# A change to a kernel

A Trainium2 kernel in raw Bass. Each change is traced through the code before it is run; then its result is given, and at the end why.

## The inputs

From the reference program:

~~~python
D_MODEL = 1024
BATCH = 1
SEQ = 256
DEPTH = 2
N_A_LAYERS = DEPTH // 2
N_B_LAYERS = DEPTH - N_A_LAYERS
CHUNK = 128
GMLP_WIDTH = 2 * D_MODEL
GMLP_GROUPS = 16
GMLP_GROUP_DIM = GMLP_WIDTH // GMLP_GROUPS
N_HEADS = 16
HEAD_DIM = D_MODEL // N_HEADS
Q_BLOCK = 128
FFN_HIDDEN = -(-8 * D_MODEL // (3 * 256)) * 256
EPS = 1e-6
CHUNK_2 = 64
HEAD_DIM_2 = 64
ROPE_THETA = 10000.0
D_FF = 2816
DSA_Q_BLOCK = 32
A_HEADS = D_MODEL // (4 * HEAD_DIM_2)
A_VDIM = 2 * HEAD_DIM_2
B_HEADS = D_MODEL // (2 * HEAD_DIM_2)
IDX_HEADS = 8
IDX_DIM = 32
TOPK_MAX = 256
C_HEADS = D_MODEL // HEAD_DIM_2
C_LEFT_CHUNKS = 8
MAX_REL = 256
REL_TABLE = MAX_REL + CHUNK_2
MIX_WIDTH = A_HEADS * A_VDIM + B_HEADS * HEAD_DIM_2
EVEN_SIZES = (2 * A_HEADS * HEAD_DIM_2, 2 * A_HEADS * HEAD_DIM_2, A_HEADS * A_VDIM,
              B_HEADS * HEAD_DIM_2, B_HEADS * HEAD_DIM_2, B_HEADS * HEAD_DIM_2,
              IDX_HEADS * IDX_DIM, IDX_DIM, IDX_HEADS)
EVEN_PROJ = sum(EVEN_SIZES)
def setup_inputs(seed=0):
    out = dict(first_inputs(seed))
    for name, value in second_inputs(seed + 1).items():
        if name != "x":
            out[name + "_2"] = value
    return out
def setup_inputs(seed=0):
    import zlib
    import numpy as np
    out = dict(_drawn_inputs(seed))
    spreads = {}
    factors = {'a_b_in': 5.176,
     'a_ln_g': 4.747,
     'a_ln_b': 52.954,
     'kv_ada_b': 2.995,
     'k_norm_g': 4.038,
     'b_q_norm_g': 3.518,
     'even_subln_2': 60.931,
     'odd_rel_bias_2': 5.204,
     'norm_g_2': 2.816}
    for name, (base, spread) in spreads.items():
        noise = np.random.default_rng([zlib.crc32(name.encode()), seed]).standard_normal(out[name].shape)
        drawn = base * np.exp(spread * noise) if base else spread * noise
        out[name] = __import__('jax').numpy.asarray(drawn.astype(out[name].dtype))
    for name, factor in factors.items():
        out[name] = (out[name] * factor).astype(out[name].dtype)
    return out
~~~

## The kernel

This version passes the check below. Parts that the changes do not touch are left out, as marked.

~~~python
from contextlib import ExitStack
import numpy as np
import concourse.bass as bass
from concourse import mybir
F32 = mybir.dt.float32
F32R = mybir.dt.float32r
ALU = mybir.AluOpType
ACT = mybir.ActivationFunctionType
AX_X = mybir.AxisListType.X
D = 1024
T = 256
F = 2816
EPS = 1e-6
BIG = 3e38
GONE = -3.3e38
LAMBDA_INIT = 0.8 - 0.6
MAXC = 2048
NRAW, NW = 5, 3
def cols(c0, n=512):
    return [("w", c0, c0 + n)]
def projections():
    out = []
    def add(name, src, lead, kt, groups):
        out.append((name, kt, [[(src, lead, g)] if isinstance(g, list) else g for g in groups]))
    def split(c0, n):
        return [cols(c0 + 512 * i) for i in range(n)]
    def ffn(tag, gate, up, down, lead):
        (gs, g0), (us, u0) = gate, up
        groups = []
        for i in range(5):
            groups += [((gs, lead, cols(g0 + 512 * i)),), ((us, lead, cols(u0 + 512 * i)),)]
        groups.append(((gs, lead, cols(g0 + 2560, 256)), (us, lead, cols(u0 + 2560, 256))))
        add("gu" + tag, None, None, 8, groups)
        add("dn" + tag, down, lead, 22, split(0, 2))
# ... lines 35 to 56 left out
    return out
def width(parts):
    return sum(p[1] if p[0] == "zero" else p[2] - p[1] for _, _, g in parts for p in g)
def k_pieces(kt):
    n = -(-kt // 4)
    base, more = divmod(kt, n)
    out, at = [], 0
    for i in range(n):
        k = base + (i < more)
        out.append((at, k))
        at += k
    return out
def stream():
    main = []
    for name, kt, groups in projections():
        for gi, parts in enumerate(groups):
            parts = list(parts)
            for k0, k in k_pieces(kt) if width(parts) > 128 else [(0, kt)]:
                main.append(("mm", parts, k0, k, width(parts), (name, gi)))
    ada = []
    for c in range(24):
        ada.append(("ada", [("ada_w", (0,), cols(256 * c, 256))], 0, 8, 256, c))
    for c in range(12):
        ada.append(("ada", [("ada_w", (1,), cols(256 * c, 256))], 0, 8, 256, 24 + c))
        if c < 8:
            ada.append(("ada", [("kv_ada_w", (), cols(256 * c, 256))], 0, 8, 256, 48 + c))
    for c in range(12, 24):
        ada.append(("ada", [("ada_w", (1,), cols(256 * c, 256))], 0, 8, 256, 24 + c))
    items = ada[:8]
    ada = ada[8:]
    for i, m in enumerate(main):
        items.append(m)
        if i % 3 and ada:
            items.append(ada.pop(0))
    assert not ada
    out, off = [], 0
    for kind, parts, k0, k, n, tag in items:
        out.append((kind, off, parts, k0, k, n, tag))
        off += 128 * k * n
    return out, off
COLS = [("c", 8), ("ada_b", 96), ("kv_ada_b", 16), ("pre_mix_g", 16), ("post_mix_g", 16),
        ("pre_ffn_g", 16), ("post_ffn_g", 16), ("kv_norm_g", 8), ("a_b_u", 16), ("a_ln_g", 16),
        ("a_ln_b", 16), ("norm_g", 96), ("subln", 1), ("q_norm", 1), ("k_norm", 1), ("b_f", 1), ("lam", 4)]
COL, NCOL = {}, 0
# ... lines 101 to 103 left out
CSTS = [("ident", 128), ("ones", 128), ("bd64", 128), ("rot64", 128), ("rot32", 128), ("cos64", 256),
        ("sin64", 256), ("cos32", 256), ("sin32", 256), ("causal", 256), ("chunk", 256), ("tri", 128)]
CST, NCST = {}, 0
# ... lines 107 to 111 left out
    def rot(d):
        m = np.zeros((128, 128), np.float32)
        for i in range(128):
            low = i % d < d // 2
            m[i + d // 2 if low else i - d // 2, i] = -1.0 if low else 1.0
        return m
    def rope(d):
        inv = np.float32(10000.0) ** (-np.arange(0, d, 2, dtype=np.float32) / np.float32(d))
        ang = np.arange(T, dtype=np.float32)[None, :] * inv.astype(np.float32)[:, None]
        rows = p % (d // 2)
        return np.cos(ang).astype(np.float32)[rows], np.sin(ang).astype(np.float32)[rows]
# ... lines 123 to 131 left out
class Engine:
    def __init__(self, name, sem):
        self.name, self.sem = name, sem
        self.n = 0
        self.queue = []
        self.waited = {}
    def wait(self, tokens):
# ... lines 139 to 150 left out
        for s, v in need.items():
            if v > self.waited.get(s, 0):
                self.waited[s] = v
                self.queue.append(("wait", s, v))
    def op(self, fn, after=(), sig=True):
        self.wait(list(after))
        if not sig:
            self.queue.append(("op", fn, None, 0))
            return None
        self.n += 1
        self.queue.append(("op", fn, self.sem, 1))
        return (self.sem, self.n)
    def dma(self, fn, slot, after=()):
        self.wait(list(after))
        slot.count += 16
        self.queue.append(("op", fn, slot.sem, 16))
        return (slot.sem, slot.count)
    def play(self, eng):
        for x in self.queue:
            if x[0] == "wait":
                eng.wait_ge(x[1], x[2])
            else:
                ins = x[1](eng)
                if x[2] is not None:
                    ins.then_inc(x[2], x[3])
class Slot:
    def __init__(self, ap, sem=None):
        self.ap, self.sem, self.count, self.free = ap, sem, 0, []
class Ring:
    def __init__(self, slots):
        self.slots, self.i = slots, 0
    def take(self):
        s = self.slots[self.i % len(self.slots)]
        self.i += 1
        return s
def build(nc, w_d, col_d, cst_d, x_d, row_d, bs_d, ws_d, rel_d, out_d):
    ctx = ExitStack()
    with ctx:
        def sem(name):
            return ctx.enter_context(nc.semaphore(name))
        base = nc.sbuf_base
        total = (nc.sbuf_usable_end - base) // 32 * 32 - 32
        ctx.enter_context(nc.sbuf_tensor("arena", [128, total // 4], F32))
        base = (base + 31) // 32 * 32
        at = [0]
        def place(name, shape, dt, off):
            return nc.alloc_sbuf_tensor_at(name, shape, dt, offset=base + off)
        def area(nbytes):
            off = at[0]
            at[0] += (nbytes + 31) // 32 * 32
            assert at[0] <= total, (at[0], total)
            return off
        def sb(name, shape, dt=F32):
            n = 4
            for s in shape[1:]:
                n *= s
            return place(name, shape, dt, area(n))
        raw = [Slot(sb(f"raw{i}", [128, MAXC]), sem(f"s_raw{i}")) for i in range(NRAW)]
        whr = [Slot(sb(f"wh{i}", [128, MAXC], F32R)) for i in range(NW)]
        wlr = [Slot(sb(f"wl{i}", [128, MAXC], F32R)) for i in range(NW)]
        x = sb("x", [128, 8, T])
        hh = Slot(sb("hh", [128, 8, T], F32R))
        hl = Slot(sb("hl", [128, 8, T], F32R))
        ta = Ring([Slot(sb(f"ta{i}", [128, 4, T])) for i in range(2)])
        tb = Ring([Slot(sb(f"tb{i}", [128, 4, T])) for i in range(2)])
        big = area(2 * 22 * T * 4)
        hidh = Slot(place("hidh", [128, 22, T], F32R, big))
        hidl = Slot(place("hidl", [128, 22, T], F32R, big + 22 * T * 4))
        side = area(16384)
        cst = sb("cst", [128, NCST])
        col = sb("col", [128, NCOL])
        mod = sb("mod", [128, 112])
        cact = sb("cact", [128, 8])
        der = sb("der", [128, 10, 8])
        eps = sb("eps", [128, 1])
        red = Ring([Slot(sb(f"red{i}", [128, T])) for i in range(2)])
        rsq = sb("rsq", [128, T])
        rs = Slot(sb("rs", [128, T]))
        small = sb("small", [128, 64])
        def C(name):
            o, w = CST[name]
            return cst[:, o:o + w]
        def colat(name, i=0):
            return col[:, COL[name] + i:COL[name] + i + 1]
        ident, ones = C("ident"), C("ones")
        pst = [ctx.enter_context(nc.psum_tensor(f"pp{i}", [128, 2, 512], F32)) for i in range(4)]
        banks = [Slot(pst[i // 2][:, i % 2, :]) for i in range(8)]
        class Pair:
            def __init__(self, i):
                self.t = pst[i]
                self.b = (banks[2 * i], banks[2 * i + 1])
                self.tiles = self.t[:, :, :].rearrange("p b (m t) -> p (b m) t", t=T)
                self.rows = self.t[:, :, :]
            def free(self):
                return [self.b[0].free, self.b[1].free]
            def release(self, tok):
                self.b[0].free = [tok]
                self.b[1].free = [tok]
        pairs = Ring([Pair(0), Pair(1), Pair(2)])
        misc = Ring([banks[6], banks[7]])
        sp = Engine("sp", sem("s_sp"))
        act = Engine("act", sem("s_act"))
        dve = Engine("dve", sem("s_dve"))
        pe = Engine("pe", sem("s_pe"))
        pool = Engine("pool", sem("s_pool"))
        load_slot = {}
        def load(name, dst, src, after=()):
            s = Slot(None, sem("s_ld_" + name))
            load_slot[name] = pool.dma(lambda e: e.dma_start(dst, src), s, after)
            return load_slot[name]
        t_col = load("col", col[:, :], col_d)
        t_cst = load("cst", cst[:, :], cst_d)
        t_x = load("x", x[:, :, :], x_d.rearrange("(k p) t -> p k t", p=128))
        v = place("v", [128, 2, 2048], F32, big)
        wsT = place("wsT", [128, 16, 128], F32, big + 16384)
        bsb = place("bsb", [128, 16, 128], F32, big + 24576)
        binr = place("binr", [128, 2048], F32, big + 32768)
        t_ws = load("ws", wsT[:, :, :], ws_d.rearrange("s (g t) -> s g t", g=16))
        t_bin = load("bin", binr[:, :], row_d.partition_broadcast(128))
        t_bs = load("bs", bsb[:, :, :].rearrange("p g t -> p (g t)"), bs_d.partition_broadcast(128))
        t_eps = pool.op(lambda e: e.memset(eps[:, :], EPS))
        items, _ = stream()
        state = {"dma": 0, "prep": 0, "use": 0}
        landed, ready, freed = {}, {}, set()
        def start_loads(upto):
            while state["dma"] < min(upto, len(items)):
                i = state["dma"]
                if i >= NRAW and i - NRAW not in freed:
                    return
                kind, off, parts, k0, kt, n, tag = items[i]
                s = raw[i % NRAW]
                src = w_d[off:off + 128 * kt * n].rearrange("(p f) -> p f", p=128)
                landed[i] = sp.dma(lambda e, d=s.ap[:, 0:kt * n], src=src: e.dma_start(d, src), s, s.free)
                state["dma"] += 1
        mm_index = {}
        count = 0
        for i, it in enumerate(items):
            if it[0] == "mm":
                mm_index[i] = count
                count += 1
        def prepare(upto):
            while state["prep"] < min(upto, len(items)):
                i = state["prep"]
                kind, off, parts, k0, kt, n, tag = items[i]
                if kind == "mm":
                    s = raw[i % NRAW]
                    j = mm_index[i]
                    h, l = whr[j % NW], wlr[j % NW]
                    w = kt * n
                    th = act.op(lambda e, o=h.ap[:, 0:w], a=s.ap[:, 0:w]: e.activation(o, a, ACT.Copy),
                                [landed[i], h.free])
                    tl = dve.op(lambda e, o=l.ap[:, 0:w], a=s.ap[:, 0:w], b=h.ap[:, 0:w]:
                                e.tensor_tensor(o, a, b, ALU.subtract), [landed[i], th, l.free])
                    s.free = [th, tl]
                    ready[i] = (th, tl)
                    freed.add(i)
                    start_loads(i + NRAW + 1)
                state["prep"] += 1
        start_loads(NRAW)
        def mm(out, lhsT, rhs, start, stop, after=(), sig=False, **kw):
            return pe.op(lambda e: e.matmul(out, lhsT, rhs, start=start, stop=stop, skip_group_check=True, **kw),
                         after, sig)
        def transpose(out, in_, idn, after=(), sig=False):
            return pe.op(lambda e: e.transpose(out, in_, idn), after, sig)
        def activation(out, in_, func, after=(), **kw):
            return act.op(lambda e: e.activation(out, in_, func, **kw), after)
        def tt(out, a, b, op, after=()):
            return dve.op(lambda e: e.tensor_tensor(out, a, b, op), after)
        def stt(out, a, s, b, op0, op1, after=()):
            return dve.op(lambda e: e.scalar_tensor_tensor(out=out, in0=a, scalar=s, in1=b, op0=op0, op1=op1), after)
        def ts(out, a, s1, s2, op0, op1=None, after=()):
            if op1 is None:
                return dve.op(lambda e: e.tensor_scalar(out, a, s1, s2, op0), after)
            return dve.op(lambda e: e.tensor_scalar(out, a, s1, s2, op0, op1), after)
        t_cact = activation(cact[:, :], col[:, 0:8], ACT.Silu, [t_col])
        mod_tok = {}
        def ada_piece(i):
            kind, off, parts, k0, kt, n, c = items[i]
            s = raw[i % NRAW]
            w = s.ap[:, 0:2048].rearrange("p (k n) -> p k n", k=8)
            b = misc.take()
            for m in range(2):
                for k in range(8):
                    t = mm(b.ap[:, m:m + 1], w[:, k, m * 128:(m + 1) * 128], cact[:, k:k + 1], k == 0, k == 7,
                           [landed[i], t_cact, b.free] if m == 0 and k == 0 else (), sig=(m == 1 and k == 7))
            s.free = [t]
            freed.add(i)
            start_loads(i + NRAW + 1)
            bias = col[:, COL["ada_b"] + 2 * c:COL["ada_b"] + 2 * c + 2]
            b.free = [tt(mod[:, 2 * c:2 * c + 2], b.ap[:, 0:2], bias, ALU.add, [t])]
            mod_tok[c // 4] = b.free[0]
        def next_piece():
            while items[state["use"]][0] == "ada":
                i = state["use"]
                ada_piece(i)
                state["use"] += 1
                state["prep"] = max(state["prep"], state["use"])
            i = state["use"]
            j, seen = i, 0
            while j < len(items) and seen < 3:
                seen += items[j][0] == "mm"
                j += 1
            prepare(j)
            state["use"] += 1
            return i
        def group(name, gi, xh, xl, xtok, mode, pair=None):
            pair = pair or pairs.take()
            done = 0
            ktot = None
            while True:
                i = next_piece()
                kind, off, parts, k0, kt, n, tag = items[i]
                assert tag == (name, gi), (tag, name, gi)
                j = mm_index[i]
                last = i + 1 >= len(items) or all(
                    items[q][6] != tag or items[q][0] != "mm" for q in range(i + 1, min(i + 4, len(items))))
                wh = whr[j % NW].ap[:, 0:kt * n].rearrange("p (k n) -> p k n", k=kt)
                wl = wlr[j % NW].ap[:, 0:kt * n].rearrange("p (k n) -> p k n", k=kt)
                th, tl = ready[i]
                nm = n // 128 if mode == "T" else 2
                first = k0 == 0
                for m in range(nm):
                    if mode == "T":
                        out = pair.tiles[:, m, :]
                        fresh = first and m % 2 == 0
                    else:
                        out = pair.rows[:, m, 0:n]
                        fresh = first
                    for k in range(kt):
                        for q, xx in enumerate((xh, xl)):
                            a = [th, xtok[k0 + k][q]]
                            if first and k == 0 and q == 0:
                                a.append(pair.free())
                            xa = xx[:, k0 + k, :]
                            if mode == "T":
                                lh, rh = wh[:, k, m * 128:(m + 1) * 128], xa
                            else:
                                lh, rh = xa[:, m * 128:(m + 1) * 128], wh[:, k, :]
                            t = mm(out, lh, rh, fresh and k == 0 and q == 0, False, a,
                                   sig=(m == nm - 1 and k == kt - 1 and q == 1))
                whr[j % NW].free = [t, tl]
                for m in range(nm):
                    out = pair.tiles[:, m, :] if mode == "T" else pair.rows[:, m, 0:n]
                    for k in range(kt):
                        xa = xh[:, k0 + k, :]
                        if mode == "T":
                            lh, rh = wl[:, k, m * 128:(m + 1) * 128], xa
                        else:
                            lh, rh = xa[:, m * 128:(m + 1) * 128], wl[:, k, :]
                        t = mm(out, lh, rh, False, last and k == kt - 1, [tl],
                               sig=(m == nm - 1 and k == kt - 1))
                wlr[j % NW].free = [t]
                if last:
                    return pair, t
        def split(dsth, dstl, src, after, waitfree=()):
            th = activation(dsth, src, ACT.Copy, [after, waitfree])
            tl = tt(dstl, src, dsth, ALU.subtract, [th, after])
            return th, tl
        def stats(parts, n_feat):
            b = misc.take()
            for i, (src, toks) in enumerate(parts):
                a, r = ta.take(), red.take()
                t = activation(a.ap[:, :, :], src, ACT.Square, [toks, a.free])
                t = dve.op(lambda e, o=r.ap[:, :], s=a.ap[:, :, :].rearrange("p k t -> p t k"):
                           e.tensor_reduce(o, s, AX_X, ALU.add), [t, r.free])
                a.free = [t]
                tm = mm(b.ap[:, 0:T], ones, r.ap[:, :], i == 0, i == len(parts) - 1,
                        [t, t_cst, b.free if i == 0 else None], sig=True)
                r.free = [tm]
            t = activation(rsq[:, :], b.ap[:, 0:T], ACT.Sqrt, [tm, t_eps, state.get("rsq")],
                           bias=eps[:, 0:1], scale=1.0 / n_feat)
            b.free = [t]
            t = dve.op(lambda e: e.reciprocal(rs.ap[:, :], rsq[:, :]), [t, rs.free])
            state["rsq"] = t
            return t
        def bc4(ap, n=4):
            return ap.unsqueeze(1).to_broadcast([128, n, ap.shape[-1]])
        x_tok = [t_x, t_x]
        def make_h(acols, bcols, t_rs, after):
            toks = []
            last = None
            for m in range(8):
                if m % 4 == 0:
                    s = tb.take()
                o = s.ap[:, m % 4, :]
                t = stt(o, x[:, m, :], acols[:, m:m + 1], rs.ap[:, :], ALU.mult, ALU.mult,
                        [x_tok[m // 4], t_rs, after, s.free if m % 4 == 0 else None])
                if bcols is None:
                    th = activation(hh.ap[:, m, :], o, ACT.Copy, [t, hh.free])
                    tl = tt(hl.ap[:, m, :], o, hh.ap[:, m, :], ALU.subtract, [th, hl.free])
                else:
                    th = activation(hh.ap[:, m, :], o, ACT.Identity, [t, hh.free, after], bias=bcols[:, m:m + 1])
                    tl = stt(hl.ap[:, m, :], o, bcols[:, m:m + 1], hh.ap[:, m, :], ALU.add, ALU.subtract,
                             [th, hl.free])
                toks.append((th, tl))
                if m % 4 == 3:
                    s.free = [tl]
            rs.free = [tl]
            return toks
        def residual(outs, scols, after):
            t_rs = stats([(p.tiles[:, :, :], [t]) for p, t in outs], D)
            for half, (p, t0) in enumerate(outs):
                s = tb.take()
                for m in range(4):
                    t = stt(s.ap[:, m, :], p.tiles[:, m, :], scols[:, 4 * half + m:4 * half + m + 1], rs.ap[:, :],
                            ALU.mult, ALU.mult, [t0, t_rs, after, s.free if m == 0 else None])
                p.release(t)
                xa = x[:, 4 * half:4 * half + 4, :]
                t = tt(xa, xa, s.ap[:, :, :], ALU.add, [t, x_tok])
                s.free = [t]
                x_tok[half] = t
            rs.free = [t]
        def x_stats():
            return stats([(x[:, 4 * i:4 * i + 4, :], [x_tok[i]]) for i in range(2)], D)
        def both(name, xh, xl, xtok, mode="T"):
            return [group(name, g, xh, xl, xtok, mode) for g in range(2)]
        def modcols(sec):
            return mod[:, 8 * sec:8 * sec + 8]
        def pcols(name, i):
            return col[:, COL[name] + 8 * i:COL[name] + 8 * i + 8]
        ndr = [0]
        def scaled(gains, sec, add_one):
            o = der[:, ndr[0] % 10, :]
            ndr[0] += 1
            t = stt(o, modcols(sec), 1.0 if add_one else 0.0, gains, ALU.add, ALU.mult, [mod_tok[sec], t_col])
            return o, t
        def swiglu(tag, toks):
            name = "gu" + tag
            ht = []
            hidh.free, hidl.free = [hidh.free], [hidl.free]
            for i in range(6):
                nt = 4 if i < 5 else 2
                if i < 5:
                    pg, tg = group(name, 2 * i, hh.ap, hl.ap, toks, "T")
                    g_ps = pg.tiles[:, :, :]
                else:
                    pg, tg = group(name, 10, hh.ap, hl.ap, toks, "T")
                    g_ps = pg.tiles[:, 0:2, :]
                a = ta.take()
                t = activation(a.ap[:, 0:nt, :], g_ps, ACT.Silu, [tg, a.free])
                if i < 5:
                    pg.release(t)
                    pu, tu = group(name, 2 * i + 1, hh.ap, hl.ap, toks, "T")
                    u_ps = pu.tiles[:, :, :]
                else:
                    pu, tu = pg, tg
                    u_ps = pg.tiles[:, 2:4, :]
                s = tb.take()
                t = tt(s.ap[:, 0:nt, :], a.ap[:, 0:nt, :], u_ps, ALU.mult, [t, tu, s.free])
                pu.release(t)
                a.free = [t]
                th, tl = split(hidh.ap[:, 4 * i:4 * i + nt, :], hidl.ap[:, 4 * i:4 * i + nt, :],
                               s.ap[:, 0:nt, :], t, [hidh.free, hidl.free])
                s.free = [th, tl]
                ht += [(th, tl)] * nt
            hh.free = hl.free = [tu]
            outs = both("dn" + tag, hidh.ap, hidl.ap, ht)
            hidh.free = hidl.free = [outs[1][1]]
            return outs
        t_tri = tt(wsT[:, :, :], wsT[:, :, :], bc4(C("tri"), 16), ALU.mult, [t_ws, t_cst])
        while items[state["use"]][0] == "ada":
            ada_piece(state["use"])
            state["use"] += 1
            state["prep"] = max(state["prep"], state["use"])
        t_rs = x_stats()
        a0, ta0 = scaled(pcols("pre_mix_g", 0), 1, True)
        htok = make_h(a0, modcols(0), t_rs, [ta0, mod_tok[0]])
        bst = small[:, 0:48].rearrange("p (a g s) -> p a g s", a=2, g=4)
        mv = small[:, 48:52].rearrange("p (a s) -> p a s", a=2)
        rstd = small[:, 52:54]
        v_tok = []
        for g in range(4):
            p, t = group("a_v", g, hh.ap, hl.ap, htok, "N")
            s = tb.take()
            bias = binr[:, 512 * g:512 * g + 512]
            t = tt(s.ap[:, :, :].rearrange("p (a b) t -> p a (b t)", a=2), p.rows, bc4(bias, 2), ALU.add,
                   [t, t_bin, s.free])
            p.release(t)
            vg = v[:, :, 512 * g:512 * g + 512]
            t = activation(vg, s.ap[:, :, :].rearrange("p (a b) t -> p a (b t)", a=2), ACT.Gelu_apprx_tanh, [t])
            s.free = [t]
            for a in range(2):
                t = dve.op(lambda e, o=bst[:, a, g, :], i=v[:, a, 512 * g:512 * g + 512]: e.bn_stats(o, i), [t])
        for a in range(2):
            t = dve.op(lambda e, o=mv[:, a, :], i=bst[:, a, :, :].rearrange("p g s -> p (g s)"): e.bn_aggr(o, i), [t])
        t = activation(rstd, mv[:, :, 1], ACT.Sqrt, [t, t_eps], bias=eps[:, 0:1])
        t = dve.op(lambda e: e.reciprocal(rstd, rstd), [t])
        for a in range(2):
            t_v = ts(v[:, a, :], v[:, a, :], mv[:, a, 0:1], rstd[:, a:a + 1], ALU.subtract, ALU.mult, [t])
# ... lines 540 to 549 left out
        def gelu_u(g):
            p, tg = group("a_u", g, hh.ap, hl.ap, htok, "T")
            a = ta.take()
            for m in range(4):
                t = activation(a.ap[:, m, :], p.tiles[:, m, :], ACT.Gelu_apprx_tanh, [tg, a.free, t_col],
                               bias=colat("a_b_u", 4 * g + m))
            p.release(t)
            return a, t, tg
# ... lines 558 to 574 left out
        hidh.free = [t_sp_pe, sp_tok[-1]]
        hidl.free = [t_sp_pe, sp_tok[-1]]
# ... lines 577 to 587 left out
        hh.free = hl.free = [tg]
        outs = both("a_out", hidh.ap, hidl.ap, ht)
        hidh.free = hidl.free = [outs[1][1]]
        def after_mix(layer):
            s1, t1 = scaled(pcols("post_mix_g", layer), 6 * layer + 2, False)
            residual(outs, s1, [t1])
            a1, t1 = scaled(pcols("pre_ffn_g", layer), 6 * layer + 4, True)
            return make_h(a1, modcols(6 * layer + 3), x_stats(), [t1, mod_tok[6 * layer + 3]])
        htok = after_mix(0)
        outs = swiglu("0", htok)
        s1, t1 = scaled(pcols("post_ffn_g", 0), 5, False)
        residual(outs, s1, [t1])
        t_rs = x_stats()
# ... lines 601 to 604 left out
        PT = Ring([Slot(place(f"PT{i}", [128, T], F32, side + 10240 + 1024 * i)) for i in range(4)])
# ... lines 606 to 621 left out
        t2 = activation(lf[1][:, :], lf[0][:, :], ACT.Abs, [t])
        t2 = activation(lf[1][:, :], lf[1][:, :], ACT.Exp, [t2], scale=-1.0)
        t2 = activation(lf[1][:, :], lf[1][:, :], ACT.Ln, [t2], bias=1.0)
# ... lines 625 to 627 left out
        t_d = ts(nD[:, :], dT[:, :], -1.0, None, ALU.mult, after=[t])
        def head_norm(p, t0, gcol, dst, scale):
            a = ta.take()
            t = activation(a.ap[:, :, :], p.tiles, ACT.Square, [t0, a.free])
# ... lines 632 to 667 left out
        def attention(units, sbanks, tbanks, finish):
# ... lines 669 to 672 left out
            o_bank = {}
            def scores(u):
                nk = u["nk"]
                u["s"] = []
                for terms in u["subs"]:
# ... lines 678 to 693 left out
                    u["s"].append((sbuf, k, t))
            def exps(u):
                nk = u["nk"]
                u["p"] = []
                for sbuf, k, t in u["s"]:
                    pb = Pb.take()
                    t = activation(pb.ap[:, 0:nk], sbuf.ap[:, 0:nk], ACT.Exp, [t, pb.free], scale=-1.0,
                                   bias=st[:, k, 0:1], accum_out=st[:, k, 1:2])
                    sbuf.free = [t]
                    u["p"].append((pb, k, t))
            def normalise(u):
                nk = u["nk"]
                rt = []
# ... lines 707 to 711 left out
                else:
# ... lines 713 to 718 left out
                    u["w"] = (p0, t)
            def turn(u):
                nk = u["nk"]
                pb, t = u["w"]
                b = T_r.take()
                for kb in range(nk // 128):
                    tt_ = transpose(b.ap[:, 128 * kb:128 * kb + 128], pb.ap[:, 128 * kb:128 * kb + 128], ident,
                                    [t, b.free], sig=(kb == nk // 128 - 1))
                pb.free = [tt_]
                pt = PT.take()
                t = activation(pt.ap[:, 0:nk], b.ap[:, 0:nk], ACT.Copy, [tt_, pt.free])
                b.free = [t]
                u["pt"] = (pt, t)
            def values(u):
                pt, t = u["pt"]
                if u["tile"] not in o_bank:
                    o_bank[u["tile"]] = O_r.take()
                b = o_bank[u["tile"]]
                out = b.ap[u["rows"], 128 * u["qb"]:128 * u["qb"] + 128]
                n = u["nk"] // 128
                for kb in range(n):
                    tv = mm(out, u["v"](kb), pt.ap[:, 128 * kb:128 * kb + 128], kb == 0, kb == n - 1,
                            [t, u["vtok"], b.free], sig=(kb == n - 1))
                pt.free = [tv]
                if u["last"]:
                    finish(u["tile"], b, tv)
            for i in range(len(live) + 3):
                for stage, lag in ((scores, 0), (exps, 0), (normalise, 1), (turn, 2), (values, 3)):
                    if 0 <= i - lag < len(live):
                        stage(live[i - lag])
        def plain_units(qq, kk, vt, mask, after, extra=None, heads=16):
            us = []
            for h in range(heads):
                for qb in range(2):
                    nk = 128 * (qb + 1)
                    r = slice(64 * (h % 2), 64 * (h % 2) + 64)
                    terms = [(0, nk, qq[r, h // 2, 128 * qb:128 * qb + 128], kk[r, h // 2, 0:nk])]
                    if extra:
                        terms += extra(h, qb, nk)
                    us.append(dict(subs=[terms], nk=nk, mask=mask(qb), after=after, rows=r, tile=h // 2, qb=qb,
                                   v=(lambda kb, h=h: vt[:, kb, 64 * h:64 * h + 64]), vtok=after,
                                   last=(h % 2 == 1 and qb == 1)))
            return us
        def cmask(name):
            m = C(name)
            return lambda qb: m[:, 128:256] if qb == 0 else m
        ho = [None] * 8
        def forget_terms(h, qb, nk):
            r = slice(64 * (h % 2), 64 * (h % 2) + 64)
            c = 64 * (h % 2) + h
            one = ident[r, c:c + 1]
            return [(0, nk, dT[r, 128 * qb:128 * qb + 128], one.to_broadcast([64, nk])),
                    (0, nk, one.to_broadcast([64, 128]), nD[r, 0:nk])]
        def finish_fox(tile, b, t):
            s = tb.take()
            t = tt(s.ap[:, 0, :], b.ap[:, 0:T], gT[:, tile, :], ALU.mult, [t, t_gate, s.free])
            b.free = [t]
            th, tl = split(hh.ap[:, tile, :], hl.ap[:, tile, :], s.ap[:, 0, :], t, [hh.free, hl.free])
            s.free = [th, tl]
            ho[tile] = (th, tl)
        attention(plain_units(qT, kT, vv, cmask("causal"), [qk_tok, t_vv, t_d], forget_terms),
                  banks[0:3], banks[3:6], finish_fox)
        hidh.free = hidl.free = [ho[7][0], ho[7][1], (pe.sem, pe.n)]
        outs = both("o", hh.ap, hl.ap, list(ho))
        hh.free = hl.free = [outs[1][1]]
        htok = after_mix(1)
        outs = swiglu("1", htok)
        s1, t1 = scaled(pcols("post_ffn_g", 1), 11, False)
        residual(outs, s1, [t1])
        half_g = sb("half_g", [128, 4, 8])
        hg = {}
        for n, i in enumerate((1, 5, 7, 11)):
            hg[i] = (half_g[:, n, :], ts(half_g[:, n, :], pcols("norm_g", i), 0.5, None, ALU.mult, after=[t_col]))
        def ffn2(tag, pre, post):
            htok = make_h(pcols("norm_g", pre), None, x_stats(), [])
            outs = swiglu(tag, htok)
            residual(outs, hg[post][0], [hg[post][1]])
        def mix_h(i):
            return make_h(pcols("norm_g", i), None, x_stats(), [])
        prod = small[0:64, 56:58]
        el = small[:, 58:60]
        nlam = small[:, 60:61]
        lp = col[0:64, COL["lam"]:COL["lam"] + 4].rearrange("p (a b) -> p a b", b=2)
        t = tt(prod, lp[:, :, 0], lp[:, :, 1], ALU.mult, [t_col])
        b = misc.take()
        t = mm(b.ap[:, 0:2], ones[0:64, :], prod, True, True, [t, b.free], sig=True)
        t = activation(el, b.ap[:, 0:2], ACT.Exp, [t])
        b.free = [t]
        t_lam = stt(nlam, el[:, 1:2], LAMBDA_INIT, el[:, 0:1], ALU.subtract, ALU.subtract, [t])
        sub8 = small[:, 61:62]
        t_sub = ts(sub8, colat("subln"), 1.0 - LAMBDA_INIT, None, ALU.mult, after=[t_col])
        ffn2("2", 0, 1)
        htok = mix_h(2)
        aq = place("aq", [128, 4, T], F32, big)
# ... lines 813 to 825 left out
        for s in rl.slots:
            s.free = [big_free]
        def rope(p, t0, nt, kind, dst, scale, keep=False):
            a = ta.take()
            t = activation(a.ap[:, :, :], p.tiles, ACT.Copy, [t0, a.free])
# ... lines 831 to 850 left out
        a.free = [a.free, t]
        t_iw = ts(iw[:, :, :], b.ap[:, 0:256].rearrange("p (n c) -> p n c", n=2)[:, :, 0:8], 0.0625, None, ALU.mult,
                  after=[t, big_free])
        b.free = [t_iw]
# ... lines 855 to 881 left out
        def top64(rounds):
            t = t_acc
            for _ in range(rounds):
                for qb in range(2):
                    nk = 128 * (qb + 1)
                    s8, o = top8[:, qb, :], sc[:, qb, 0:nk]
                    t = dve.op(lambda e, a=s8, b=o: e.max(a, b), [t])
                    t = dve.op(lambda e, a=s8, b=o: e.match_replace(b, a, b, GONE), [t])
            return t
# ... lines 891 to 905 left out
        hh.free = hl.free = [t]
# ... lines 907 to 917 left out
        def finish_a(tile, b, t):
            t = dve.op(lambda e, o=oa[:, tile, :], i=b.ap[:, 0:T]: e.tensor_copy(o, i), [t, big_free])
            b.free = [t]
            oa_tok.append(t)
# ... lines 922 to 928 left out
        a.free = [tm]
# ... lines 930 to 934 left out
        s.free = [t]
        th, tl = split(hh.ap[:, 0:4, :], hl.ap[:, 0:4, :], oa[:, :, :], t, [hh.free, hl.free])
        ho[0:4] = [(th, tl)] * 4
        def finish_at(first):
            def f(tile, b, t):
                th, tl = split(hh.ap[:, first + tile, :], hl.ap[:, first + tile, :], b.ap[:, 0:T], t,
                               [hh.free, hl.free])
                b.free = [th, tl]
                ho[first + tile] = (th, tl)
            return f
        attention(plain_units(bq, bk, bv, lambda qb: sel[:, qb, 0:128 * (qb + 1)], [t_bq, t_bk, t_bv, t_sel],
                              heads=8), banks[0:3], banks[3:6], finish_at(4))
        hidh.free = hidl.free = [ho[3][0], ho[3][1], ho[7][0], ho[7][1], (pe.sem, pe.n)]
        outs = both("even_out", hh.ap, hl.ap, list(ho))
        hh.free = hl.free = [outs[1][1]]
# ... lines 950 to 963 left out
        for g in range(2):
            p, t = group("odd", 2 + g, hh.ap, hl.ap, htok, "T")
            t_ok = dve.op(lambda e, o=ok[:, 4 * g:4 * g + 4, :], i=p.tiles: e.tensor_copy(o, i), [t, big_free])
            p.release(t_ok)
        for g in range(2):
            p, t = group("odd", 4 + g, hh.ap, hl.ap, htok, "N")
            hh.free = hl.free = [t]
            t_ov = activation(ov[:, :, 512 * g:512 * g + 512], p.rows, ACT.Copy, [t, big_free])
            p.release(t_ov)
        ho = [None] * 8
        def bias_terms(h, qb, nk):
            return [(128 * kb, 128 * kb + 128, bT[:, h, 128 * (qb - kb):128 * (qb - kb) + 128], ident)
                    for kb in range(qb + 1)]
        us = plain_units(oq, ok, ov, lambda qb: None, [t_oq, t_ok, t_ov, t_rel], bias_terms)
        attention(us, banks[0:3], banks[3:6], finish_at(0))
        hidh.free = hidl.free = [ho[7][0], ho[7][1], (pe.sem, pe.n)]
        outs = both("odd_out", hh.ap, hl.ap, list(ho))
        hh.free = hl.free = [outs[1][1]]
        residual(outs, pcols("norm_g", 9), [])
        ffn2("5", 10, 11)
        s_out = Slot(None, sem("s_out"))
        ov_d = out_d.rearrange("(k p) t -> p k t", p=128)
        for i in range(2):
            t = sp.dma(lambda e, i=i: e.dma_start(ov_d[:, 4 * i:4 * i + 4, :], x[:, 4 * i:4 * i + 4, :]), s_out,
                       [x_tok[i]])
        sp.wait([t])
        assert state["use"] == len(items)
        block = ctx.enter_context(nc.Block())
        @block.sync
        def _(e):
            sp.play(e)
        @block.gpsimd
        def _(e):
            pool.play(e)
        @block.scalar
        def _(e):
            act.play(e)
        @block.vector
        def _(e):
            dve.play(e)
        @block.tensor
        def _(e):
            pe.play(e)
# ... lines 1007 to 1009 left out
    for kind, off, parts, k0, kt, n, tag in items:
        blocks = []
        for src, lead, g in parts:
# ... lines 1013 to 1024 left out
def pack_columns(inputs):
    def c(a):
        return np.asarray(a).reshape(-1, 128).T
# ... lines 1028 to 1030 left out
    made = {
# ... lines 1032 to 1036 left out
        "subln": c(inputs["even_subln_2"]), "q_norm": c(np.tile(inputs["b_q_norm_g"][0], 2)),
        "k_norm": c(np.tile(inputs["k_norm_g"], 2)), "b_f": c(np.concatenate([f16, z, f16, z])),
# ... lines 1039 to 1041 left out
def lay_out_bias(rel):
    k, q = np.arange(128)[:, None], np.arange(T)[None, :]
    out = rel[:, np.maximum(q - k + 63, 0)].transpose(1, 0, 2)
    return np.ascontiguousarray(np.where((k // 64 <= q // 64)[:, None, :], out, np.float32(-BIG)))
def kernel(**inputs):
# ... lines 1047 to 1058 left out
    aps = {n: nc.dram_tensor("in_" + n, a.shape, F32, kind="ExternalInput").ap() for n, a in arrays.items()}
    out = nc.dram_tensor("out_T", (D, T), F32, kind="ExternalOutput").ap()
# ... lines 1061 to 1064 left out
~~~

## The check

Each version is built for the chip and then run in the instruction-level simulator with its race detector on. The run must end, and the outputs must be finite and agree with the reference within bounds. A version can fail by a data race, a semaphore race, a deadlock, NaN or inf, wrong values, a read of memory that it has not written, or a refusal by the build. The simulator fills memory that was never written with NaN and refuses most reads of bytes that still belong to an earlier tile. The race detector takes semaphore waits and drains, with what follows from them, as order. Queue order serves between TensorE's matmuls and transposes, except in the row-tile case below; on another engine it does not order a compute instruction's write after an earlier compute instruction's read, whatever the distance. It also counts as data races, when nothing orders them, two engines on one PSUM bank and 32-partition quadrant, reads included; two matmuls from different row tiles of one tiling mode into one bank and quadrant; and two Pool instructions in which different Q7 cores both read or both write the same 16 partitions, the cores being counted from each operand's start partition. A wait on an engine's compute instruction covers its earlier compute instructions. Most reads of SBUF or PSUM bytes last written under another tensor's name are refused, padding included.

## Change 1, to the kernel above

~~~diff
--- before.py
+++ after.py
@@ -223,7 +223,7 @@
         cact = sb("cact", [128, 8])
         der = sb("der", [128, 10, 8])
         eps = sb("eps", [128, 1])
-        red = Ring([Slot(sb(f"red{i}", [128, T])) for i in range(2)])
+        gv = Ring([Slot(sb(f"gv{i}", [128, 256])[:, :]) for i in range(2)])
         rsq = sb("rsq", [128, T])
         rs = Slot(sb("rs", [128, T]))
         small = sb("small", [128, 64])
@@ -265,9 +265,6 @@
         wsT = place("wsT", [128, 16, 128], F32, big + 16384)
         bsb = place("bsb", [128, 16, 128], F32, big + 24576)
         binr = place("binr", [128, 2048], F32, big + 32768)
-        t_ws = load("ws", wsT[:, :, :], ws_d.rearrange("s (g t) -> s g t", g=16))
-        t_bin = load("bin", binr[:, :], row_d.partition_broadcast(128))
-        t_bs = load("bs", bsb[:, :, :].rearrange("p g t -> p (g t)"), bs_d.partition_broadcast(128))
         t_eps = pool.op(lambda e: e.memset(eps[:, :], EPS))
         items, _ = stream()
         state = {"dma": 0, "prep": 0, "use": 0}
@@ -307,6 +304,10 @@
                     start_loads(i + NRAW + 1)
                 state["prep"] += 1
         start_loads(NRAW)
+        late = [landed[NRAW - 1]]
+        t_ws = load("ws", wsT[:, :, :], ws_d.rearrange("s (g t) -> s g t", g=16), late)
+        t_bin = load("bin", binr[:, :], row_d.partition_broadcast(128), late)
+        t_bs = load("bs", bsb[:, :, :].rearrange("p g t -> p (g t)"), bs_d.partition_broadcast(128), late)
         def mm(out, lhsT, rhs, start, stop, after=(), sig=False, **kw):
             return pe.op(lambda e: e.matmul(out, lhsT, rhs, start=start, stop=stop, skip_group_check=True, **kw),
                          after, sig)
@@ -329,11 +330,24 @@
             s = raw[i % NRAW]
             w = s.ap[:, 0:2048].rearrange("p (k n) -> p k n", k=8)
             b = misc.take()
-            for m in range(2):
+            if i < 8 and i % 2 == 0:
+                for m in range(2):
+                    for k in range(8):
+                        t = mm(b.ap[:, m:m + 1], w[:, k, m * 128:(m + 1) * 128], cact[:, k:k + 1], k == 0, k == 7,
+                               [landed[i], t_cact, b.free], sig=(m == 1 and k == 7))
+                s.free = [t]
+            else:
+                a = gv.take()
                 for k in range(8):
-                    t = mm(b.ap[:, m:m + 1], w[:, k, m * 128:(m + 1) * 128], cact[:, k:k + 1], k == 0, k == 7,
-                           [landed[i], t_cact, b.free] if m == 0 and k == 0 else (), sig=(m == 1 and k == 7))
-            s.free = [t]
+                    if k == 0:
+                        t = ts(a.ap, w[:, k, :], cact[:, 0:1], None, ALU.mult, after=[landed[i], t_cact, a.free])
+                    else:
+                        t = stt(a.ap, w[:, k, :], cact[:, k:k + 1], a.ap, ALU.mult, ALU.add, [t])
+                s.free = [t]
+                for m in range(2):
+                    t = mm(b.ap[:, m:m + 1], a.ap[:, m * 128:(m + 1) * 128], ones[:, 0:1], True, True,
+                           [t, t_cst, b.free] if m == 0 else (), sig=(m == 1))
+                a.free = [t]
             freed.add(i)
             start_loads(i + NRAW + 1)
             bias = col[:, COL["ada_b"] + 2 * c:COL["ada_b"] + 2 * c + 2]
@@ -369,60 +383,61 @@
                 th, tl = ready[i]
                 nm = n // 128 if mode == "T" else 2
                 first = k0 == 0
-                for m in range(nm):
+                def product(m, k, w, xx, after, stop=False, sig=False):
+                    wa, xa = w[:, k, :], xx[:, k0 + k, :]
                     if mode == "T":
-                        out = pair.tiles[:, m, :]
-                        fresh = first and m % 2 == 0
+                        out, lh, rh = pair.tiles[:, m, :], wa[:, m * 128:(m + 1) * 128], xa
                     else:
-                        out = pair.rows[:, m, 0:n]
-                        fresh = first
-                    for k in range(kt):
-                        for q, xx in enumerate((xh, xl)):
-                            a = [th, xtok[k0 + k][q]]
-                            if first and k == 0 and q == 0:
-                                a.append(pair.free())
-                            xa = xx[:, k0 + k, :]
-                            if mode == "T":
-                                lh, rh = wh[:, k, m * 128:(m + 1) * 128], xa
-                            else:
-                                lh, rh = xa[:, m * 128:(m + 1) * 128], wh[:, k, :]
-                            t = mm(out, lh, rh, fresh and k == 0 and q == 0, False, a,
-                                   sig=(m == nm - 1 and k == kt - 1 and q == 1))
+                        out, lh, rh = pair.rows[:, m, 0:n], xa[:, m * 128:(m + 1) * 128], wa
+                    fresh = first and k == 0 and w is wh and xx is xh and (mode == "N" or m % 2 == 0)
+                    return mm(out, lh, rh, fresh, stop, after, sig)
+                if last:
+                    toks = []
+                    for m in range(nm):
+                        for k in range(kt):
+                            xt = xtok[k0 + k]
+                            product(m, k, wh, xh, [th, xt[0], pair.free() if first and k == 0 else None])
+                            product(m, k, wh, xl, [xt[1]])
+                            t = product(m, k, wl, xh, [tl], k == kt - 1, k == kt - 1)
+                        toks.append(t)
+                    whr[j % NW].free = [t, tl]
+                    wlr[j % NW].free = [t]
+                    pair.toks = [toks[min(m | 1, nm - 1)] for m in range(len(toks))]
+                    return pair, t
+                for k in range(kt):
+                    xt = xtok[k0 + k]
+                    for m in range(nm):
+                        product(m, k, wh, xh, [th, xt[0], pair.free() if first and k == 0 else None])
+                        t = product(m, k, wh, xl, [xt[1]], sig=(m == nm - 1 and k == kt - 1))
                 whr[j % NW].free = [t, tl]
-                for m in range(nm):
-                    out = pair.tiles[:, m, :] if mode == "T" else pair.rows[:, m, 0:n]
-                    for k in range(kt):
-                        xa = xh[:, k0 + k, :]
-                        if mode == "T":
-                            lh, rh = wl[:, k, m * 128:(m + 1) * 128], xa
-                        else:
-                            lh, rh = xa[:, m * 128:(m + 1) * 128], wl[:, k, :]
-                        t = mm(out, lh, rh, False, last and k == kt - 1, [tl],
-                               sig=(m == nm - 1 and k == kt - 1))
+                for k in range(kt):
+                    for m in range(nm):
+                        t = product(m, k, wl, xh, [tl], sig=(m == nm - 1 and k == kt - 1))
                 wlr[j % NW].free = [t]
-                if last:
-                    return pair, t
         def split(dsth, dstl, src, after, waitfree=()):
             th = activation(dsth, src, ACT.Copy, [after, waitfree])
             tl = tt(dstl, src, dsth, ALU.subtract, [th, after])
             return th, tl
-        def stats(parts, n_feat):
-            b = misc.take()
-            for i, (src, toks) in enumerate(parts):
-                a, r = ta.take(), red.take()
-                t = activation(a.ap[:, :, :], src, ACT.Square, [toks, a.free])
-                t = dve.op(lambda e, o=r.ap[:, :], s=a.ap[:, :, :].rearrange("p k t -> p t k"):
-                           e.tensor_reduce(o, s, AX_X, ALU.add), [t, r.free])
-                a.free = [t]
-                tm = mm(b.ap[:, 0:T], ones, r.ap[:, :], i == 0, i == len(parts) - 1,
-                        [t, t_cst, b.free if i == 0 else None], sig=True)
-                r.free = [tm]
-            t = activation(rsq[:, :], b.ap[:, 0:T], ACT.Sqrt, [tm, t_eps, state.get("rsq")],
-                           bias=eps[:, 0:1], scale=1.0 / n_feat)
-            b.free = [t]
-            t = dve.op(lambda e: e.reciprocal(rs.ap[:, :], rsq[:, :]), [t, rs.free])
-            state["rsq"] = t
-            return t
+        class Stats:
+            def __init__(self, n_tiles):
+                self.b, self.i, self.n = misc.take(), 0, n_tiles
+            def add(self, src, toks):
+                if self.i % 4 == 0:
+                    self.a = ta.take()
+                sq = self.a.ap[:, self.i % 4, :]
+                t = activation(sq, src, ACT.Square, [toks, self.a.free if self.i % 4 == 0 else None])
+                self.tm = mm(self.b.ap[:, 0:T], ones, sq, self.i == 0, self.i == self.n - 1,
+                             [t, t_cst, self.b.free if self.i == 0 else None], sig=True)
+                self.i += 1
+                if self.i % 4 == 0:
+                    self.a.free = [self.tm]
+            def done(self):
+                t = activation(rsq[:, :], self.b.ap[:, 0:T], ACT.Sqrt, [self.tm, t_eps, state.get("rsq")],
+                               bias=eps[:, 0:1], scale=1.0 / (128 * self.n))
+                self.b.free = [t]
+                t = dve.op(lambda e: e.reciprocal(rs.ap[:, :], rsq[:, :]), [t, rs.free])
+                state["rsq"] = t
+                return t
         def bc4(ap, n=4):
             return ap.unsqueeze(1).to_broadcast([128, n, ap.shape[-1]])
         x_tok = [t_x, t_x]
@@ -447,21 +462,37 @@
                     s.free = [tl]
             rs.free = [tl]
             return toks
-        def residual(outs, scols, after):
-            t_rs = stats([(p.tiles[:, :, :], [t]) for p, t in outs], D)
-            for half, (p, t0) in enumerate(outs):
+        def residual(outs, scols, after, more=True):
+            y = Stats(8)
+            for half, (p, _) in enumerate(outs):
+                for m in range(4):
+                    y.add(p.tiles[:, m, :], p.toks[m])
+            t_rs = y.done()
+            nx = Stats(8) if more else None
+            for half, (p, _) in enumerate(outs):
                 s = tb.take()
                 for m in range(4):
-                    t = stt(s.ap[:, m, :], p.tiles[:, m, :], scols[:, 4 * half + m:4 * half + m + 1], rs.ap[:, :],
-                            ALU.mult, ALU.mult, [t0, t_rs, after, s.free if m == 0 else None])
+                    k = 4 * half + m
+                    t = stt(s.ap[:, m, :], p.tiles[:, m, :], scols[:, k:k + 1], rs.ap[:, :],
+                            ALU.mult, ALU.mult, [p.toks[m], t_rs, after, s.free if m == 0 else None])
+                    if m % 2 == 1:
+                        xa = x[:, k - 1:k + 1, :]
+                        t2 = tt(xa, xa, s.ap[:, m - 1:m + 1, :], ALU.add, [t, x_tok])
+                        if more:
+                            nx.add(x[:, k - 1, :], [t2])
+                            nx.add(x[:, k, :], [t2])
                 p.release(t)
-                xa = x[:, 4 * half:4 * half + 4, :]
-                t = tt(xa, xa, s.ap[:, :, :], ALU.add, [t, x_tok])
-                s.free = [t]
-                x_tok[half] = t
+                s.free = [t2]
+                x_tok[half] = t2
             rs.free = [t]
+            state["x"] = nx.done() if more else None
         def x_stats():
-            return stats([(x[:, 4 * i:4 * i + 4, :], [x_tok[i]]) for i in range(2)], D)
+            if "x" not in state:
+                s = Stats(8)
+                for k in range(8):
+                    s.add(x[:, k, :], [x_tok[k // 4]])
+                state["x"] = s.done()
+            return state["x"]
         def both(name, xh, xl, xtok, mode="T"):
             return [group(name, g, xh, xl, xtok, mode) for g in range(2)]
         def modcols(sec):
@@ -507,7 +538,6 @@
             outs = both("dn" + tag, hidh.ap, hidl.ap, ht)
             hidh.free = hidl.free = [outs[1][1]]
             return outs
-        t_tri = tt(wsT[:, :, :], wsT[:, :, :], bc4(C("tri"), 16), ALU.mult, [t_ws, t_cst])
         while items[state["use"]][0] == "ada":
             ada_piece(state["use"])
             state["use"] += 1
@@ -515,6 +545,7 @@
         t_rs = x_stats()
         a0, ta0 = scaled(pcols("pre_mix_g", 0), 1, True)
         htok = make_h(a0, modcols(0), t_rs, [ta0, mod_tok[0]])
+        t_tri = tt(wsT[:, :, :], wsT[:, :, :], bc4(C("tri"), 16), ALU.mult, [t_ws, t_cst])
         bst = small[:, 0:48].rearrange("p (a g s) -> p a g s", a=2, g=4)
         mv = small[:, 48:52].rearrange("p (a s) -> p a s", a=2)
         rstd = small[:, 52:54]
@@ -742,8 +773,8 @@
                 pt.free = [tv]
                 if u["last"]:
                     finish(u["tile"], b, tv)
-            for i in range(len(live) + 3):
-                for stage, lag in ((scores, 0), (exps, 0), (normalise, 1), (turn, 2), (values, 3)):
+            for i in range(len(live) + 4):
+                for stage, lag in ((scores, 0), (exps, 1), (normalise, 2), (turn, 3), (values, 4)):
                     if 0 <= i - lag < len(live):
                         stage(live[i - lag])
         def plain_units(qq, kk, vt, mask, after, extra=None, heads=16):
@@ -789,10 +820,10 @@
         hg = {}
         for n, i in enumerate((1, 5, 7, 11)):
             hg[i] = (half_g[:, n, :], ts(half_g[:, n, :], pcols("norm_g", i), 0.5, None, ALU.mult, after=[t_col]))
-        def ffn2(tag, pre, post):
+        def ffn2(tag, pre, post, more=True):
             htok = make_h(pcols("norm_g", pre), None, x_stats(), [])
             outs = swiglu(tag, htok)
-            residual(outs, hg[post][0], [hg[post][1]])
+            residual(outs, hg[post][0], [hg[post][1]], more)
         def mix_h(i):
             return make_h(pcols("norm_g", i), None, x_stats(), [])
         prod = small[0:64, 56:58]
@@ -980,7 +1011,7 @@
         outs = both("odd_out", hh.ap, hl.ap, list(ho))
         hh.free = hl.free = [outs[1][1]]
         residual(outs, pcols("norm_g", 9), [])
-        ffn2("5", 10, 11)
+        ffn2("5", 10, 11, False)
         s_out = Slot(None, sem("s_out"))
         ov_d = out_d.rearrange("(k p) t -> p k t", p=128)
         for i in range(2):
~~~

### Trace

**Step 1, the hunks in order.**
- `red` (2 slots of [128, T]) becomes `gv` (2 slots of [128, 256] whose `ap` is already sliced).
- The `ws`, `bin` and `bs` loads move after `start_loads(NRAW)` and wait on `landed[4]`.
- `ada_piece`: even pieces below 8 stay on PE. The others multiply and add on DVE into `gv`, then use two matmuls against `ones[:, 0:1]` into a misc bank.
- `group`: new `product` helper. A last piece runs m outer and a non-last piece runs k outer. `pair.toks` is new.
- `stats` becomes class `Stats`: ACT squares per tile, PE sums, no DVE reduce.
- `residual` gets per-tile tokens, x updated in pairs of tiles, and `nx` statistics of the new x. `x_stats` returns the cached `state["x"]`.
- `t_tri` moves after the first `make_h`.
- Attention lags become 0,1,2,3,4.
- `ffn2` takes `more`, and the last call passes False.

**Step 2, space and names.** `gv` has 2 x 1024 bytes, the same as `red`, so later offsets keep their places. The printed lines hold no other use of `red` or `stats` outside the replaced hunks; the left-out lines cannot be checked.

**Step 3, late loads.** `late = [landed[NRAW - 1]]` is the token of raw4 at 16. Can the next load on raw4 (item 9) supply part of that 16? Item 9 waits on `s.free` of item 4, which is an even ada piece on PE that itself waited on `landed[4]`. The value therefore reaches 16 before item 9 is issued. Pool's memset of `eps` still signals as its first op. The first reads wait: the bias add has `t_bin` and `t_tri` has `t_ws`. The reader of `bsb` is left out. No cycle arises, since the token was emitted earlier.

**Step 4, ada on DVE.** Piece 1: slot gv0 and raw1, w [128, 8, 256]. k=0 is `ts(a.ap, w[:, 0, :], cact[:, 0:1], ...)`, waiting on `landed[1]`, `t_cact` and `a.free`=[]. k=1..7 use `stt` in place, each waiting on the previous token, so the same-engine RAW that the Trainium skill's VectorE page warns of is covered. All operands start at partition 0 and are F32. `s.free=[t]` names the last read of raw1.
- The matmuls: m=0 waits on the last `stt`, `t_cst` and `b.free`. m=1 follows on PE and signals. Does m=1's start destroy column 0? It clears bits, not data, and column 0 is already complete.
- Sum over partitions of sum_k w·c equals the old product.
- Piece 3 uses gv1. Piece 5 returns to gv0 and waits on piece 1's second matmul through `a.free=[t]`. Pieces 8 to 55 alternate likewise, with the last under the same waits. The bias add still waits on `t`, which is not None since `sig=(m == 1)`.
- In the even branch `t` is the signal of the last matmul only, and the repeated waits are harmless.

**Step 5, queue cycles.** DVE now stands on `landed[i]`. Could DVE block what frees that load? Load i is emitted after item i-5 is in `freed`, and every token in its `s.free` was emitted before it. Every wait points backward in emission order, so in-order queues cannot form a cycle here.

**Step 6, `group` start flags.** T, non-last, k=0: m=0 wh·xh starts and clears bank 0; then wh·xl adds; m=1 has no start, so its columns 256..511 have clear bits and are overwritten. m=2 starts bank 1 and m=3 overwrites. k=1 adds everywhere. The wl pass never starts, because `w is wh` is false.
- T, first and last at once (kt ≤ 4, or width 128): m=0 runs fully, and at width 128 nm is 1, so that is all; in a wider group m=1 then finds its bits clear, then m=2 starts the other bank. Nothing needed is cleared.
- N: each m has its own bank and one start at k=0.
- dn pieces for kt=22: n=6 pieces, k sizes 4,4,4,4,3,3. Only k0=0 is `first`; the last piece adds. Products remain wh·xh, wh·xl, wl·xh.

**Step 7, `group` waits.** Every wh·xh waits on `th` and `xt[0]`, each xl on `xt[1]`, each wl on `tl`. `pair.free()` is asked at k=0 of every m. In a non-last piece `whr.free=[t, tl]`, with t the signalled last xl product. In a last piece t is the final wl product. Neither t is None. `product` is called within the same trip, so its captured `wh`, `k0` and `first` are current.

**Step 8, early reads of a pair.** For nm=4, `pair.toks` = toks[1], toks[1], toks[3], toks[3]. ACT squares tile 0 of bank 0 after m=1 finished, while PE may write bank 1. Is any bank shared then? The PSUM page's collision rule is per bank and quadrant; bank 0 has no PE writer left. A DVE `stt` on the same bank waits on `t_rs`, which follows all eight squares. `p.release(t)` with the last `stt` then covers both readers. nm=1 gives index min(1,0)=0, in range.

**Step 9, `Stats`.** Tile 0 takes ta A, and tiles 0..3 write its four columns. After tile 3 `a.free=[tm]`. Tile 4 takes B. The next Stats returns to A and waits on that matmul. Start is at i=0 and stop at 7, with 1/(128·8)=1/1024. `y` is done before `nx` takes its misc bank, and bank reuse waits on `b.free` at i=0. `rsq` is rewritten only after `state["rsq"]`.

**Step 10, `residual` and x.** m=1: `t2` adds x[0:2] after its `stt`; `nx` squares wait on `t2`. m=3 does x[2:4]. Half 1 ends with x[6:8]. ACT reads of x precede the next residual's write through its `t_rs`. `rs.free=[t]` is set before `nx.done()` rewrites `rs`, so the reciprocal waits on the last `stt`. Could the cached token be stale? Each printed residual but the last recomputes it, and `rs` is next read by `make_h`. If left-out `head_norm` overwrote `rs` before a second use, it would matter; the printed lines do not show that. With `more=False`, no x_stats follows and `x_tok` still guards the output DMA.

**Step 11, `t_tri`.** It still writes `wsT` before the spatial part, on DVE, waiting on `t_ws` and `t_cst`. Its readers are left out but come later in emission.

**Step 12, attention lags.** Now scores(i) is emitted before exps(i-1). With one sub and three banks, scores(3) reuses unit 0's bank; exps(0) was emitted at trip 1. The last unit, live n-1, gets values at trip n+3, which `len(live) + 4` includes. exps→turn keeps distance 2, so Pb pressure is unchanged; turn→values is unchanged.
- Two-sub units hold two score buffers each, so two units need four. The score ring, the number of `st` entries and the A-layer bank split are left out. The printed calls use three banks only for one-sub units. Scores→normalise grows from one trip to two. This stays open.

**Step 13, weighing.** No certain fault was met. The riskiest printed access is ACT's square of bank 0 during PE's bank 1 writes, closed by `pair.toks = [toks[min(m | 1, nm - 1)] ...]`. The remaining doubt is the hidden ring depth for two-sub units, which would give a race or wrong values. The forecast is a pass.

Verdict before the run: it passes the check (chance of passing: 75 in 100).

### Result

The version passed the check.

## Why change 1 passed

A near version failed with a data race:

~~~text
PsumBankConflict: PSUM bank conflict (core 0): Activation READ(pp1) and the earlier PE WRITE(pp1) both use PSUM bank 2, partitions 0-31, and nothing orders them: the earlier instruction is PE instruction #1082 and engine Activation is only synchronized with PE instructions through #1070.
Prior Instruction I-7872 :  PE Matmult out=[dt.float32@pp1_set+256:[[1024, 128], [1, 256]]] in=[dt.float32r@hidh_67_set+3840:[[5632, 128], [1, 256]], dt.float32r@wl2_59_set+1664:[[2048, 128], [1, 128]]] start_tensor_calc=False stop_tensor_calc=True tile_size=(128, 128) tile_position=(0, 0)  update:S[s_pe]++1
[cut]
~~~

From that version to this one:

~~~diff
--- before.py
+++ after.py
@@ -403,5 +403,5 @@
                     whr[j % NW].free = [t, tl]
                     wlr[j % NW].free = [t]
-                    pair.toks = toks
+                    pair.toks = [toks[min(m | 1, nm - 1)] for m in range(len(toks))]
                     return pair, t
                 for k in range(kt):
~~~

The weakest point is the early read of a half-finished pair. Each bank of a pair holds two T-mode tiles of 256 columns. `residual` now squares `p.tiles[:, m, :]` on ScalarE as soon as `p.toks[m]` arrives, while TensorE still works through later `m`. With `[toks[min(m | 1, nm - 1)] ...]` and `nm` 4 the tokens are those of tiles 1, 1, 3, 3, so a bank is read only after both its tiles are finished. Of that pair, TensorE may then still be writing only the other bank.

The near version used `pair.toks = toks`. Its message fits exactly: the write at `pp1+256` is tile 1, in bank 2 with tile 0. Its weight offset 1664 is 3·512+128, so k=3 and m=1, and `stop_tensor_calc=True` marks that tile's last product. ScalarE was synchronized only through #1070. That is 12 instructions earlier, or three products for each of four k, which is tile 0's end.

The deciding rule is the PSUM page's and the checker's: two engines may not touch one bank and 32-partition quadrant at once, disjoint columns included. On the chip this raises `PSUM_COLLISION` and can corrupt reads; the near version was not run there. VectorE's later reads wait on `t_rs`, after all eight squares.

The trace in hindsight. The forecast was right. Step 8 decided it: it lists the tokens as toks[1], toks[1], toks[3], toks[3] and sees that bank 0 has no TensorE writer left when it is squared. The near version's message confirms that this line is needed. Step 12 left the score ring and `st` depth open, with the ring for two-sub units in left-out lines; step 10 left `head_norm` and `rs` open; steps 2, 3 and 11 leaned on unseen uses of `red` and unseen readers of `bsb` and `wsT`. The pass settles these for the simulator's check only.

To carry over. When a change lets another engine read one tile of a PSUM tensor before the whole group is done, check that the token covers every TensorE write to that tile's bank and quadrant, not only to its columns.
